# A change to a kernel

A Trainium2 kernel in Tile. Each change is traced through the code before it is run; then its result is given, and at the end why.

## The inputs

From the reference program:

~~~python
D_MODEL = 2048
BATCH = 1
SEQ = 512
DEPTH = 1
DEC_BATCH = 8
DEC_SEQ = 16
PAST_LEN = 512
CHUNK = 64
Q_BLOCK = 128
A_HEADS = 8
A_DK = 64
A_DV = 2 * A_DK
A_WIDTH = A_HEADS * A_DV
B_HEAD = 64
B_WIDTH = D_MODEL - A_WIDTH
B_HEADS = B_WIDTH // B_HEAD
W_RANK = 64
A_RANK = 64
G_RANK = 128
RW_COLS = 3 * B_WIDTH + W_RANK + A_RANK + G_RANK
RW_SPLITS = [B_WIDTH, 2 * B_WIDTH, 3 * B_WIDTH, 3 * B_WIDTH + W_RANK, 3 * B_WIDTH + W_RANK + A_RANK]
IN_COLS = 3 * A_WIDTH + RW_COLS
D_FF = 5632
FFN_CONV = 3
EPS = 1e-6
GN_EPS = 64e-5
kernel_name = 'hymba_diffattn_rwkv7_convffn_stream'
_first_inputs = setup_inputs
_narrow_inputs = setup_inputs
~~~

The reference program's inputs, by name, type and shape:

~~~text
x_prompt: float32 [1, 512, 2048]
x_sample: float32 [8, 16, 2048]
c_prompt: float32 [1, 2048]
c_sample: float32 [8, 2048]
cache_k: float32 [1, 8, 512, 8, 128]
cache_v: float32 [1, 8, 512, 8, 128]
state_wkv: float32 [1, 8, 16, 64, 64]
state_shift: float32 [1, 8, 3328]
state_ffn_conv: float32 [1, 8, 2, 11264]
w_ada: float32 [1, 2048, 12288]
b_ada: float32 [1, 12288]
g_pre_mix: float32 [1, 2048]
g_post_mix: float32 [1, 2048]
g_pre_ffn: float32 [1, 2048]
g_post_ffn: float32 [1, 2048]
w_in: float32 [1, 2048, 6400]
lam_q1: float32 [1, 64]
lam_k1: float32 [1, 64]
lam_q2: float32 [1, 64]
lam_k2: float32 [1, 64]
g_subln: float32 [1, 128]
mu_shift: float32 [1, 3328]
w0: float32 [1, 1024]
w_w2: float32 [1, 64, 1024]
a0: float32 [1, 1024]
w_a2: float32 [1, 64, 1024]
w_g2: float32 [1, 128, 1024]
k_k: float32 [1, 1024]
k_a: float32 [1, 1024]
r_k: float32 [1, 16, 64]
ln_x_w: float32 [1, 1024]
ln_x_b: float32 [1, 1024]
w_out: float32 [1, 2048, 2048]
w_up: float32 [1, 2048, 11264]
w_conv_ffn: float32 [1, 3, 11264]
w_down: float32 [1, 5632, 2048]
~~~

## The kernel

This version passes the check below. Parts that the changes do not touch are left out, as marked.

~~~python
import math
from contextlib import ExitStack
import concourse.bass as bass
import concourse.tile as tile
from concourse import mybir
from concourse._compat import with_exitstack
F32 = mybir.dt.float32
F16 = mybir.dt.float16
I32 = mybir.dt.int32
AF = mybir.ActivationFunctionType
ALU = mybir.AluOpType
AX = mybir.AxisListType
P = 128
D = 2048
KD = 16
TP = 512
NS = 8
TS = 16
T = TP + NS * TS
HN = ((0, 384), (384, 640))
HF = ((320, 640), (0, 320))
DFF = 5632
NPAIR = DFF // P
SECS = (6, 6, 6, 2, 6, 6, 6, 6)
HT = T // 2
NPE = 6
WS = 3
WF = 4
WH = 5
RING = 5
NE = 2
EPS = 1e-6
GN_EPS = 64e-5
SW = 64.0
SH = 16.0
INV = 1.0 / (SW * SH)
LAM_INIT = 0.8 - 0.6 * math.exp(-0.3 * 0)
C_DEC = math.exp(-0.5)
V_BADA = 0
V_GPM = 96
V_GPO = 112
V_GPF = 128
V_GPOF = 144
V_MU = 160
V_W0 = 186
V_A0 = 194
V_KK = 202
V_KA = 210
V_RK = 218
V_LNW = 226
V_LNB = 234
V_GSUB = 242
NV = V_GSUB + 1
C_BONE = 0
C_CEN = 128
C_MP = 256
C_MS = 320
C_SM = 384
C_DP = 386
C_DS = 450
C_SEL = 530
C_NEG = 539
C_LM = 795
C_E16 = 797
NC = 813
C_ID = NC
# ... lines 67 to 96 left out
class Interleave:
    SLACK = 0.4
    class Task:
        def __init__(self, gen, prio, t):
            self.gen, self.prio, self.t, self.want, self.held, self.send = gen, prio, t, None, [], None
    def __init__(self):
        self.on = False
        self.clk = 0.0
        self.eng = {"A": 0.0, "V": 0.0}
        self.cur = None
        self.tasks = []
        self.mk = None
        self.busy_pump = False
    def start(self, banks):
        self.on = True
        self.free_at = {b: 0.0 for b in banks}
        self.pinned = set()
    def off(self):
        self.on = False
    def pe(self, cost):
        self.clk += cost
        if self.cur:
            self.cur.t = self.clk + 0.2
    def op(self, e, cost):
        s = max(self.eng[e], self.cur.t if self.cur else self.clk)
        self.eng[e] = s + cost
        if self.cur:
            self.cur.t = self.eng[e] + 0.12
    def wait(self, us):
        if self.cur:
            self.cur.t = max(self.cur.t, self.clk) + us
    def spawn(self, gen, prio, t=None):
        if t is None:
            t = self.cur.t if self.cur else self.clk
        self.tasks.append(self.Task(gen, prio, t))
        self.tasks.sort(key=lambda z: z.prio)
    def take(self):
        b = min((b for b in self.free_at if b not in self.pinned), key=lambda b: self.free_at[b])
        self.pinned.add(b)
        return b
    def unpin(self, b):
        self.pinned.discard(b)
        self.free_at[b] = self.cur.t if self.cur else self.clk
    def ready(self, z, now):
        w = z.want
        if callable(w):
            return w()
        if z.t + self.SLACK > now:
            return False
        n = w[1] if isinstance(w, tuple) else (w or 0)
        return n <= sum(1 for b, t in self.free_at.items() if b not in self.pinned and t + self.SLACK <= now)
    def resume(self, z):
# ... lines 149 to 159 left out
        prev, self.cur = self.cur, z
# ... lines 161 to 167 left out
        z.held = []
        self.cur = prev
    def pump(self):
        if not self.on or self.cur:
            return
        go = True
        while go:
            go = False
            for z in list(self.tasks):
                if self.ready(z, self.clk):
                    self.resume(z)
                    go = True
                    break
    def step(self):
        assert self.tasks
        self.pump()
        self.clk += 0.1
    def drain(self, cond):
        while not cond():
            self.step()
@with_exitstack
def layer_kernel(ctx: ExitStack, tc: tile.TileContext, xT, cT, vecs, consts, lamv, wada1, wada2,
                 winT, lora, sshT, wkv0, ckT, cvN, woutT, wupT, wdnT, chist, cwT,
                 yT, kTo, vTo, wkvp, wkvs, shTo, cvo):
    nc = tc.nc
    uid = [0, 0]
    def nm(s):
        uid[0] += 1
        return f"{s}_{uid[0]}"
    S = Interleave()
    MUL, ADD, SUB = ALU.mult, ALU.add, ALU.subtract
    def free(o):
        n = 1
        for d in o.shape[1:]:
            n *= d
        return n
    def mm(out, lhsT, rhs, start, stop):
        nc.tensor.matmul(out, lhsT, rhs, start=start, stop=stop, skip_group_check=True)
        n = free(out)
        if rhs.dtype == F16:
            S.pe(n / 2400 + 0.002)
        else:
            m = out.shape[0]
            S.pe(max(64, n) * 4 / 2400 / (4 if m <= 32 else 2 if m <= 64 else 1) + 0.005)
    def act(out, in_, func, scale=1.0, bias=0.0, accum=None):
        if accum is None:
            nc.scalar.activation(out, in_, func, scale=scale, bias=bias)
        else:
            nc.scalar.activation(out, in_, func, scale=scale, bias=bias, accum_out=accum)
        S.op("A", free(out) * 0.833e-3 + 0.22)
    def tt(out, a, b, op):
        nc.vector.tensor_tensor(out, a, b, op)
        S.op("V", free(out) * 1.04e-3 + 0.07)
    def ts(out, a, s1, s2=None, op0=ALU.mult, op1=None):
        if op1 is None:
            nc.vector.tensor_scalar(out, a, s1, None, op0)
        else:
            nc.vector.tensor_scalar(out, a, s1, s2, op0, op1)
        S.op("V", free(out) * 0.55e-3 + 0.07)
    def stt(out, a, s, b, op0, op1):
        nc.vector.scalar_tensor_tensor(out, a, s, b, op0, op1)
        S.op("V", free(out) * 1.04e-3 + 0.07)
    def cpy(out, a, psum=False):
        nc.vector.tensor_copy(out, a)
        S.op("V", free(out) * (1.04e-3 if psum else 0.55e-3) + 0.07)
    def rec(out, a):
        nc.vector.reciprocal(out, a)
        S.op("V", free(out) * 6.5e-3 + 0.07)
    def rmax(out, a):
        nc.vector.reduce_max(out, a, axis=AX.X)
        S.op("V", free(a) * 1.04e-3 + 0.07)
    cp = ctx.enter_context(tc.tile_pool(name="cp", bufs=1))
    dr = ctx.enter_context(tc.tile_pool(name="dr", bufs=1, space=bass.MemoryType.DRAM))
    pp = ctx.enter_context(tc.tile_pool(name="pp", bufs=1, space=bass.MemoryType.PSUM))
    wp = ctx.enter_context(tc.tile_pool(name="wp", bufs=1))
    ap_ = ctx.enter_context(tc.tile_pool(name="ap", bufs=1))
    def bank(i):
        return pp.tile([P, 512], F32, tag=f"b{i}", name=nm("ps"))
    S.mk = bank
    class Rot:
        def __init__(self, ids):
            self.ids, self.i = ids, 0
        def __call__(self):
            b = bank(self.ids[self.i % len(self.ids)])
            self.i += 1
            return b
    ident = cp.tile([P, P], F32, name="ident")
    ones = cp.tile([P, P], F32, name="ones")
    ggm = cp.tile([P, KD, 9], F32, name="ggm")
    gsf = cp.tile([P, KD, 9], F32, name="gsf")
    shf = cp.tile([P, KD, 9], F32, name="shf")
    ggf = cp.tile([P, KD, 9], F32, name="ggf")
    mxd = [dr.tile([P, 2, T], F16, name=f"mxd{i}") for i in range(KD)]
    x1d = dr.tile([P, KD, T], F32, name="x1d")
    def split(hl, st, n):
        act(hl[:, 0, :n], st[:, :n], AF.Copy, scale=SW)
        stt(hl[:, 1, :n], st[:, :n], SW, hl[:, 0, :n], MUL, SUB)
    wpools = [(wp, WS)]
    def unit(src, n):
        st = wp.tile([P, 1024], F32, tag="ws", bufs=WS, name=nm("ws"))
        nc.sync.dma_start(st[:, :n], src)
        hl = wp.tile([P, 2, 1024], F16, tag="wh", bufs=WH, name=nm("wh"))
        split(hl, st, n)
        return hl
    def gstep(ps, it, rhs, n0, n1, first, last):
        hl, kk, k = it
        n = n1 - n0
        wh_, wl_ = hl[:, 0, kk * P:(kk + 1) * P], hl[:, 1, kk * P:(kk + 1) * P]
        rh, rl = rhs(k, 0, n0, n1), rhs(k, 1, n0, n1)
        mm(ps[:, :n], wh_, rh, first, False)
        mm(ps[:, :n], wh_, rl, False, False)
        mm(ps[:, :n], wl_, rh, False, last)
    def gemm(ps, order, rhs, n0, n1):
        for i, it in enumerate(order):
            gstep(ps, it, rhs, n0, n1, i == 0, i == len(order) - 1)
            S.pump()
    def rsqrt(out, src, pool, tag):
        shp = list(src.shape)
        y = pool.tile(shp, F32, tag=tag + "y", name=nm("rsy"))
        t = pool.tile(shp, F32, tag=tag + "t", name=nm("rst"))
        hx = pool.tile(shp, F32, tag=tag + "h", name=nm("rsh"))
        ts(t.bitcast(I32), src.bitcast(I32), 1, None, ALU.arith_shift_right)
        ts(y.bitcast(I32), t.bitcast(I32), -1, 0x5F3759DF, MUL, ADD)
        ts(hx, src, -0.5)
        for it in range(3):
            tt(t, y, y, MUL)
            tt(t, t, hx, MUL)
            stt(out if it == 2 else y, t, 1.5, y, ADD, MUL)
    def split_act(hl, src, n0, n1):
        act(hl[:, 0, n0:n1], src, AF.Copy)
        tt(hl[:, 1, n0:n1], src, hl[:, 0, n0:n1], SUB)
    def sv(ap2):
        return ap2.rearrange("p (s t) -> p s t", t=TS)
    def sb(v):
        return v.unsqueeze(2).broadcast_to([P, NS, TS])
    hT = ap_.tile([P, KD, 2, T], F16, tag="A", name="hT")
    def rh_h(k, part, n0, n1):
        return hT[:, k, part, n0:n1]
    START = (49, 48, 24, 32, 40)
    mix_pool = ctx.enter_context(ExitStack())
    mc = mix_pool.enter_context(tc.tile_pool(name="mc", bufs=1))
    cst = mc.tile([P, NC], F32, name="cst")
    vec = mc.tile([P, NV], F32, name="vec")
    cta = mc.tile([P, KD, 32], F32, name="cta")
    ssh = mc.tile([P, 26, NS], F32, name="ssh")
    sho = mc.tile([P, 26, 9], F32, name="sho")
    w0h = mc.tile([P, 8], F32, name="w0h")
    a0h = mc.tile([P, 8], F32, name="a0h")
    nkk_v = mc.tile([P, 8], F32, name="nkk_v")
    ka2 = mc.tile([P, 8], F32, name="ka2")
    kb2 = mc.tile([P, 8], F32, name="kb2")
    gsub = mc.tile([P, 1], F32, name="gsub")
    lam = mc.tile([P, 1], F32, name="lam")
    dpl = mc.tile([P, 64], F32, name="dpl")
    dsl = mc.tile([P, 80], F32, name="dsl")
    lpa = mix_pool.enter_context(tc.tile_pool(name="lpa", bufs=1))
    def ext_tile():
        return lpa.tile([P, 1 + TP + NS * (TS + 1)], F32, tag="ext", bufs=3, name=nm("ext"))
    def ext_s(e):
        return e[:, 1 + TP:].rearrange("p (s t) -> p s t", t=TS + 1)
    def ext_mix(pool, e, idx, tag):
        es = ext_s(e)
        x = pool.tile([P, T], F32, tag=tag, name=nm(tag))
# ... lines 331 to 342 left out
    with ExitStack() as sx:
        sp = sx.enter_context(tc.tile_pool(name="sp", bufs=1))
        cin = sp.tile([P, KD, 9], F32, name="cin")
        gsm = sp.tile([P, KD, 9], F32, name="gsm")
        shm = sp.tile([P, KD, 9], F32, name="shm")
        lam_in = sp.tile([P, 4, 64], F32, name="lam_in")
        xs = [sp.tile([P, T], F32, name=f"x_{j}") for j in range(KD)]
# ... lines 350 to 359 left out
        cth = sp.tile([P, KD, 9], F32, name="cth")
        act(cth, cin, AF.Tanh, scale=0.5)
        ts(cth, cth, 0.5, 0.5, MUL, ADD)
        tt(cta[:, :, 0:9], cth, cin, MUL)
        acc = sp.tile([P, T], F32, name="sqs")
        for j in range(KD):
            sq = acc if j == 0 else sp.tile([P, T], F32, tag="sq", bufs=3, name=nm("sq"))
# ... lines 367 to 372 left out
        ms = sp.tile([P, 5], F32, name="ms")
        rs = sp.tile([P, 5], F32, name="rs")
        ts(ms, stb[:, 0:5], 1.0 / D, EPS, MUL, ADD)
        rsqrt(rs, ms, sp, "rq")
        rb = sp.tile([P, T], F32, name="rb")
        for n0, n1 in HN:
# ... lines 379 to 382 left out
        b1 = sp.tile([P, KD], F32, name="b1")
        g16 = sp.tile([P, KD], F32, name="g16")
# ... lines 385 to 393 left out
        for j in range(KD):
# ... lines 395 to 398 left out
            for a in range(4):
                w = sp.tile([P, 1024], F32, tag="wa", bufs=8, name=nm("wa"))
# ... lines 401 to 404 left out
            asb = sp.tile([P, 256], F32, tag="asb", bufs=2, name=nm("asb"))
# ... lines 406 to 411 left out
            xn = sp.tile([P, T], F32, tag="xn", bufs=2, name=nm("xn"))
            tt(xn, xs[j], rb, MUL)
            hf = sp.tile([P, T], F32, tag="hf", bufs=2, name=nm("hf"))
            act(hf[:, 0:TP], xn[:, 0:TP], AF.Identity, scale=gsm[:, j, 0:1], bias=shm[:, j, 0:1])
            tt(sv(hf[:, TP:T]), sv(xn[:, TP:T]), sb(gsm[:, j, 1:9]), MUL)
            tt(sv(hf[:, TP:T]), sv(hf[:, TP:T]), sb(shm[:, j, 1:9]), ADD)
            split_act(hT[:, j], hf, 0, T)
            for n, ci in enumerate(START):
                hl, kk = units0[ci], j % 8
                wh_, wl_ = hl[:, 0, kk * P:(kk + 1) * P], hl[:, 1, kk * P:(kk + 1) * P]
                for r in range(2):
                    o = pbank[ci][:, 0:TP] if r == 0 else sbank[ci]
                    n0, n1 = (0, TP) if r == 0 else (TP, T)
                    first = j == 0 and (r == 0 or n == 0)
                    mm(o, wh_, rh_h(j, 0, n0, n1), first, False)
                    mm(o, wh_, rh_h(j, 1, n0, n1), False, False)
                    mm(o, wl_, rh_h(j, 0, n0, n1), False, j == KD - 1)
        ts(w0h, vec[:, V_W0:V_W0 + 8], 0.5)
        ts(a0h, vec[:, V_A0:V_A0 + 8], 0.5)
# ... lines 431 to 434 left out
        lpr = sp.tile([P, 2, 64], F32, name="lpr")
        lsm = sp.tile([P, 2], F32, name="lsm")
        tt(lpr, lam_in[:, 0:4:2, :], lam_in[:, 1:4:2, :], MUL)
        nc.vector.reduce_sum(lsm, lpr, axis=AX.X)
        act(lsm, lsm, AF.Exp)
        stt(lam, lsm[:, 0:1], LAM_INIT, lsm[:, 1:2], ADD, SUB)
        lco = sp.tile([P, 2], F32, name="lco")
        lam1 = sp.tile([P, 1], F32, name="lam1")
        ts(lam1, lam, -1.0, -1.0, MUL, ADD)
        for j in range(2):
            stt(lco[:, j:j + 1], cst[:, C_LM + j:C_LM + j + 1], lam1, ones[:, 0:1], MUL, ADD)
        ts(dpl, cst[:, C_DP:C_DP + 64], lco[:, 0:1])
        ts(dsl, cst[:, C_DS:C_DS + 80], lco[:, 1:2])
        for ci in START:
            e = ext_tile()
            act(e[:, 1:1 + TP], pbank[ci][:, 0:TP], AF.Copy, scale=INV)
            act(ext_s(e)[:, :, 1:TS + 1], sv(sbank[ci]), AF.Copy, scale=INV)
            first_ext[ci] = e
            if ci == 49:
                sg = ext_mix(lpa, e, ci - 24, "SG")
                act(sg, sg, AF.Tanh, scale=0.5)
                ts(sg, sg, 0.5, 0.5, MUL, ADD)
            elif ci == 48:
                tw = ext_mix(lpa, e, ci - 24, "TW")
                act(tw[0:64, :], tw[0:64, :], AF.Tanh)
    lp = mix_pool.enter_context(tc.tile_pool(name="lp", bufs=1, reuse_waits="tile"))
    man = ctx.enter_context(ExitStack())
    man.enter_context(tc.manual_schedule(engines={mybir.EngineType.PE}))
    S.start([2, 3, 4, 5, 6, 7])
    gb = Rot([0, 1])
    fl = set()
    def in_chunk(ci, evac):
        us = [unit(winT[ci, :, u * 1024:(u + 1) * 1024], 1024) for u in range(2)]
        order = [(us[k // 8], k % 8, k) for k in range(KD)]
        for h, (n0, n1) in enumerate(HN):
            ps = gb()
            gemm(ps, order, rh_h, n0, n1)
            evac(h, n0, n1, ps)
    def rw_in(ci):
        e = ext_tile()
        def ev(h, n0, n1, ps):
            if h == 0:
                act(e[:, 1:385], ps[:, 0:384], AF.Copy, scale=INV)
            else:
                act(e[:, 385:513], ps[:, 0:128], AF.Copy, scale=INV)
                act(ext_s(e)[:, :, 1:TS + 1], sv(ps[:, 128:256]), AF.Copy, scale=INV)
        in_chunk(ci, ev)
        return e
    HS = (slice(0, 64), slice(64, 128))
    HB = (slice(0, 32), slice(64, 96))
    HK = (slice(32, 64), slice(96, 128))
    HB16 = (slice(0, 16), slice(64, 80))
    NB = 10
    wrow = lp.tile([P, 20], F32, name="wrow")
    nc.vector.memset(wrow, 1.0)
    zer = lp.tile([P, T], F32, tag="pts", name="zer")
    nc.vector.memset(zer, 0.0)
    tds = [dr.tile([2 * NB, 32, 2, 32], F32, name=f"td{i}") for i in range(2)]
    for z in tds:
        nc.gpsimd.dma_start(z.rearrange("b (q t) u j -> (b q) (t u j)", q=4), zer[0:8 * NB, 0:512])
    v16 = lambda z: z.rearrange("p (b t) -> p b t", t=16)
    v32 = lambda z: z.rearrange("p (b t) -> p b t", t=32)
    segs = {}
    def on_halves(pst, fn):
        for (n0, n1), ps in zip(HN, pst):
            fn(ps[:, :n1 - n0], n0, n1)
    class Seg:
        def __init__(self):
            self.AR = lp.tile([P, NB, 64], F32, tag="AR", bufs=2, name=nm("AR"))
            self.GB = lp.tile([P, NB, 128], F32, tag="GB", bufs=2, name=nm("GB"))
            self.VT = lp.tile([P, NB, 64], F32, tag="VT", bufs=2, name=nm("VT"))
    def rwkv(c, er, ek, ev):
# ... lines 507 to 512 left out
        xv = ext_mix(lp, ev, 16 + c, "xv")
        fl.add(("ext", c))
        if c > 1:
            yield lambda: ("out", c - 2) in fl
        wl = lp.tile([P, 256], F32, tag="lora", bufs=2, name=nm("lora"))
        nc.sync.dma_start(wl, lora[c])
        L0 = lp.tile([P, T], F32, tag="L0", name=nm("L0"))
        L1 = lp.tile([P, T], F32, tag="L1", name=nm("L1"))
        th = lp.tile([P, T], F32, tag="th", name=nm("th"))
        nk = lp.tile([P, T], F32, tag="nk", name=nm("nk"))
        t2 = lp.tile([P, T], F32, tag="t2", name=nm("t2"))
        dcol = lp.tile([P, 24], F32, tag="dcol", bufs=2, name=nm("dcol"))
        bo = lp.tile([P, T], F32, tag="bo", bufs=2, name=nm("bo"))
        S.wait(3.0)
        pst = yield 2
        on_halves(pst, lambda ps, n0, n1: mm(ps, wl[0:64, 0:P], tw[0:64, n0:n1], True, True))
# ... lines 529 to 534 left out
        cur, nxt = L1, L0
# ... lines 536 to 543 left out
        act(Dc, L1, AF.Exp, scale=-0.5 * C_DEC)
        act(Rc, L1, AF.Exp, scale=0.5 * C_DEC)
# ... lines 546 to 548 left out
        sq = lp.tile([P, T], F32, tag="t2", name=nm("sq"))
# ... lines 550 to 557 left out
        act(t2, th, AF.Identity, scale=ka2[:, c:c + 1], bias=kb2[:, c:c + 1])
# ... lines 559 to 564 left out
        def bonus():
            pst = yield 2
            on_halves(pst, lambda ps, n0, n1: mm(ps, cst[:, C_BONE:C_BONE + P], t2[:, n0:n1], True, True))
            on_halves(pst, lambda ps, n0, n1: tt(bo[:, n0:n1], xv[:, n0:n1], ps, MUL))
            fl.add(("bonus", c))
        S.spawn(bonus(), 1)
        S.spawn(chain(c, wl, dcol, bo), 0)
        for s in range(2):
# ... lines 573 to 575 left out
            AR, GB, VT = sg_.AR, sg_.GB, sg_.VT
            BT = lp.tile([P, NB, 64], F32, tag="BT", name=nm("BT"))
# ... lines 578 to 599 left out
            gd = dr.tile([2 * NB, 32, 32], F32, tag="gd", bufs=2, name=nm("gd"))
# ... lines 601 to 632 left out
    def inverse(c, s, gd):
        GB, VT = segs[c, s].GB, segs[c, s].VT
        td = tds[s]
        S.wait(4.0)
        yield 0
        AU = lp.tile([4 * NB, 16, 16], F32, tag="AU", bufs=2, name=nm("AU"))
        TU = lp.tile([4 * NB, 2, 16, 16], F32, tag="TU", bufs=2, name=nm("TU"))
# ... lines 640 to 642 left out
        X = TU[:, 0]
        tuf = TU.rearrange("p u t j -> p (u t j)")
        nc.gpsimd.memset(tuf, 0.0)
        nc.gpsimd.memset(tuf[:, 0:256:17], 1.0)
        S.wait(4.0)
        yield 0
        for k in range(15):
            n, m = 15 - k, k + 1
            tm = lp.tile([4 * NB, 64], F32, tag="fs", bufs=2, name=nm("fs"))
# ... lines 652 to 656 left out
        for d in range(2):
            o = slice(16 * d, 16 * d + 16)
            for u in range(2):
                nc.sync.dma_start(td[:, o, u, o], TU[2 * NB * d:2 * NB * d + 2 * NB, u])
        S.wait(4.0)
        yield 0
        for h in range(2):
            nc.sync.dma_start(VT[HB[h]], td[NB * h:NB * h + NB].rearrange("b t u j -> t b (u j)"))
        S.wait(4.0)
        yield 0
        ps, = yield 1
        UT = lp.tile([P, NB, 16], F32, tag="UT", name=nm("UT"))
# ... lines 669 to 674 left out
        ps, = yield 1
# ... lines 676 to 690 left out
    def first(sg_, i, pc, rhs_s, w):
        N = 64 * w
        def vrep(h):
            v = sg_.VT[HK[h], i, :]
            return v if w == 1 else v.unsqueeze(1).broadcast_to([32, w, 64])
        for h in range(2):
            mm(pc[HB[h], 0:N], sg_.AR[HS[h], i, 0:32], rhs_s(h), True, False)
        for h in range(2):
            mm(pc[HK[h], 0:N], ident[HK[h], HK[h]], vrep(h), True, True)
        for h in range(2):
            mm(pc[HB[h], 0:N], sg_.GB[HK[h], i, 0:32], vrep(h), False, True)
    def streams(c, ys, dcol):
        sn = lp.tile([P, NS, 64], F32, tag="sn", name=nm("sn"))
# ... lines 704 to 706 left out
        GB, AR = sg_.GB, sg_.AR
        for q in range(4):
# ... lines 709 to 711 left out
            XV = lp.tile([P, 128], F32, tag="XVs", name=nm("XVs"))
# ... lines 713 to 731 left out
    def chain(c, wl, dcol, bo):
# ... lines 733 to 736 left out
        ys = lp.tile([P, T], F32, tag="ys", bufs=2, name=nm("ys"))
        S.spawn(streams(c, ys, dcol), 1)
        St = lp.tile([P, 64], F32, tag="S", bufs=3, name=nm("S"))
# ... lines 740 to 743 left out
        for b in range(16):
# ... lines 745 to 749 left out
            GB, AR = sg_.GB, sg_.AR
            pc, = yield 1
            first(sg_, i, pc, lambda h: St[HS[h], :], 1)
            XV = lp.tile([P, 64], F32, tag="XV", bufs=2, name=nm("XV"))
# ... lines 754 to 757 left out
            S2 = lp.tile([P, 64], F32, tag="S", bufs=3, name=nm("S"))
# ... lines 759 to 766 left out
        S.cur.t = max(S.cur.t, S.clk + 0.2)
# ... lines 768 to 777 left out
        sq = lp.tile([P, T], F32, tag="t3", name=nm("sqy"))
# ... lines 779 to 783 left out
        vs = lp.tile([P, 10], F32, tag="vs", name=nm("vs"))
        vr = lp.tile([P, 10], F32, tag="vr", name=nm("vr"))
        ts(vs, vp[:, 0:10], 1.0 / 64, GN_EPS, MUL, ADD)
        rsqrt(vr, vs, lp, "vq")
        for n0, n1 in HN:
# ... lines 789 to 794 left out
        act(ys, ys, AF.Identity, scale=vec[:, V_LNW + c:V_LNW + c + 1], bias=vec[:, V_LNB + c:V_LNB + c + 1])
# ... lines 796 to 800 left out
        hl = lp.tile([P, T], F32, tag="t3", name=nm("hl")).bitcast(F16).rearrange("p (u t) -> p u t", u=2)
# ... lines 802 to 804 left out
    qbd = [lp.tile([P, NS, 32], F32, name=f"qbd{i}") for i in range(2)]
    for z in qbd:
        nc.vector.memset(z, 0.0)
    def softmax(s_ps, n, pt, D_out, dmask, extra):
        mx = lp.tile([P, 2], F32, tag="mx", bufs=3, name=nm("mx"))
        sm = lp.tile([P, 2], F32, tag="sm", bufs=3, name=nm("sm"))
# ... lines 811 to 820 left out
        ts(D_out, dmask, sm[:, 0:1])
        S.wait(0.7)
    def sub_norm(osb, n, tag):
        ssq = lp.tile([P, n], F32, tag="ssq" + tag, name=nm("ssq"))
        rr = lp.tile([P, n], F32, tag="rr" + tag, name=nm("rr"))
        for i in range(n):
            jk = lp.tile([P, P], F32, tag="jk" + tag, name=nm("jk"))
# ... lines 828 to 831 left out
        for i in range(n):
            dg = lp.tile([P, P], F32, tag="dga" + tag, bufs=2, name=nm("dga"))
            ts(dg, ident, rr[:, i:i + 1])
            dgs.append(dg)
        S.wait(0.7)
        return dgs
    ring_src = [src for h in range(8) for g in range(2)
                for src in [ckT[h, 4 * g + i] for i in range(4)] + [cvN[h, g, k] for k in range(4)]]
    ring = []
    def ring_fill(n):
        if n < len(ring_src):
            z = lp.tile([P, 512], F32, tag="ckv", bufs=RING, name=nm("ckv"))
            src = ring_src[n]
            nc.sync.dma_start(z if len(src.shape) == 2 else z.rearrange("p (i d) -> p i d", d=P), src)
            ring.append((z, max(S.clk, S.cur.t if S.cur else 0.0) + 4.0))
    for n in range(RING):
        ring_fill(n)
    def attn_streams(h, qb, kT, vtk):
        osb = lp.tile([P, 2, P], F32, tag="osbs", name=nm("osbs"))
        for g in range(2):
# ... lines 852 to 863 left out
            nw = lp.tile([P, P], F32, tag="nw", name=nm("nw"))
            tt(nw, sp2[:, 0:P], cst[:, C_NEG + g * P:C_NEG + (g + 1) * P], ADD)
            pt = lp.tile([P, T], F32, tag="pts", name=nm("pts"))
            Dm = lp.tile([P, 80], F32, tag="Dms", name=nm("Dms"))
# ... lines 868 to 872 left out
            aT = lp.tile([P, 5, 80], F32, tag="aTs", name=nm("aTs"))
# ... lines 874 to 892 left out
        om = lp.tile([P, NS * TS], F32, tag="oms", name=nm("oms"))
        act(sv(om), tp[:, 0:256].rearrange("p (s t) -> p s t", t=32)[:, :, 0:16], AF.Copy, scale=gsub[:, 0:1])
        hl = lp.tile([P, 2, NS * TS], F16, tag="hls", name=nm("hls"))
# ... lines 896 to 898 left out
    def attn_prompt(h, g, osb, qT, kT, vtk):
        for q in range(g, 8, 2):
# ... lines 901 to 904 left out
            pt = lp.tile([P, 512], F32, tag=f"ptp{g}", name=nm("ptp"))
            Dm = lp.tile([P, 64], F32, tag=f"Dmp{g}", name=nm("Dmp"))
# ... lines 907 to 912 left out
            aT = lp.tile([P, 4, 64], F32, tag=f"aTp{g}", name=nm("aTp"))
# ... lines 914 to 925 left out
    def attn_prompt_end(h, osb):
        yield lambda: ("apq", h, 0) in fl and ("apq", h, 1) in fl
        om = ext_tile() if h == ALT else lp.tile([P, T], F32, tag="vT", name=nm("om"))
# ... lines 929 to 934 left out
        hl = lp.tile([P, TP], F32, tag="ptp0", name=nm("hlp")).bitcast(F16).rearrange("p (u t) -> p u t", u=2)
# ... lines 936 to 939 left out
    ALT = 6
    def attention(h, qb, qT, kT, vT):
        if h:
            yield lambda: attended(h - 1)
        vtk = lp.tile([P, 5, P], F32, tag="vtk", name=nm("vtk"))
# ... lines 945 to 949 left out
        osb = lp.tile([P, 4, P], F32, tag="osbp", name=nm("osbp"))
# ... lines 951 to 955 left out
    def attn_in(h):
# ... lines 957 to 959 left out
        else:
            qT = lp.tile([P, TP], F32, tag="qT", name=nm("qT"))
            kT = lp.tile([P, T], F32, tag="kT", name=nm("kT"))
            vT = lp.tile([P, T], F32, tag="vT", name=nm("vT"))
        def ev_q(hf, n0, n1, ps):
            if hf == 0:
                act(qT[:, 0:384], ps[:, 0:384], AF.Copy, scale=INV)
            else:
                act(qT[:, 384:512], ps[:, 0:128], AF.Copy, scale=INV)
                for m in range(2):
                    act(qb[HS[m], :, 16 * m:16 * m + 16], sv(ps[HS[m], 128:256]), AF.Copy, scale=INV)
        def ev_to(dst):
            def f(hf, n0, n1, ps):
                act(dst[:, n0:n1], ps[:, :n1 - n0], AF.Copy, scale=INV)
            return f
        in_chunk(16 + h, ev_to(vT))
        in_chunk(8 + h, ev_to(kT))
        in_chunk(h, ev_q)
        nc.gpsimd.dma_start(kTo[h], kT)
        nc.gpsimd.dma_start(vTo[h], vT)
        S.spawn(attention(h, qb, qT, kT, vT), 2)
    comps = [(0, ggm, V_GPO, "gt"), (1, shf, 0, "sh"), (2, gsf, V_GPF, "sc"), (3, ggf, V_GPOF, "gt")]
    def ada():
        for i, out, g_off, kind in comps:
            acc = lp.tile([P, 512], F32, tag="acc", name=nm("acc"))
            for k in range(KD):
                ws = []
                for u in range(2):
                    w = wp.tile([P, 1024], F32, tag="ws", bufs=WS, name=nm("wa"))
                    nc.sync.dma_start(w, wada2[i, k, u])
                    ws.append(w)
                S.wait(6.0)
                ab, = yield 1
                for u in range(2):
# ... lines 994 to 997 left out
                    cpy(acc, ab, psum=True)
                else:
                    tt(acc, acc, ab, ADD)
                S.wait(5.5)
                yield 0
            tp, = yield 1
            for s in range(4):
                mm(tp[:, s * P:(s + 1) * P], acc[:, s * P:(s + 1) * P], ident, True, True)
            src = tp.rearrange("p (s g i) -> p g s i", s=4, g=4)[:, :, :, 0:9]
            bb = vec[:, V_BADA + 16 * (i + 2):V_BADA + 16 * (i + 3)].rearrange("p (g s) -> p g s", s=4)
# ... lines 1008 to 1013 left out
            tt(out, out, vec[:, g_off:g_off + KD].unsqueeze(2).broadcast_to([P, KD, 9]), MUL)
        fl.add("ada")
    S.spawn(ada(), 3)
    S.spawn(rwkv(0, first_ext[24], first_ext[32], first_ext[40]), 0)
    nr, na = 1, 0
    while nr < 8 or na < 8:
        can_r = nr < 8 and ("ext", nr - 1) in fl
        can_a = na < min(8, nr) and (
            na == 0 or (("ext", 7) in fl if na == ALT else attended(na - 1 - (na == ALT + 1))))
        if can_r and (nr <= na + 1 or nr == na + 2 and not can_a):
# ... lines 1024 to 1029 left out
        else:
            S.step()
    S.drain(lambda: attended(6))
    mt = ap_.tile([P, KD, 2, T], F16, tag="A", name="mt")
    there = [k for k in range(KD) if ("out", k - 8) in fl or ("as", k) in fl and ("ap", k) in fl]
    KORD = there + [k for k in range(KD) if k not in there]
    NT = len(there)
    def rh_m(k, part, n0, n1):
        return mt[:, k, part, n0:n1]
    def out_units(j):
        us = [unit(woutT[j, :, u * 1024:(u + 1) * 1024], 1024) for u in range(2)]
        return [(us[k // 8], k % 8, k) for k in KORD]
    def load_mt(ks):
        for k in ks:
            nc.sync.dma_start(mt[:, k], mxd[k])
    load_mt(there)
    early = {}
    for j in range(NE):
        order = out_units(j)
        for hf in range(2):
            early[j, hf] = (order, None)
    for hf in range(2):
        n0, n1 = HF[hf]
# ... lines 1053 to 1061 left out
    load_mt(KORD[NT:])
    nc.gpsimd.dma_start(shTo, sho)
    mix_pool.close()
    hp = ctx.enter_context(tc.tile_pool(name="hp", bufs=1, reuse_waits="tile"))
    FB = hp.tile([P, 7, 8, 2, HT], F16, tag="B", name="FB")
    op_pool = ctx.enter_context(ExitStack())
    op = op_pool.enter_context(tc.tile_pool(name="op", bufs=1, reuse_waits="tile"))
    mo = op.tile([P, KD, T], F32, name="mo")
    class SumSq:
        def __init__(self, pool, tags=("qa", "sq", "rbt"), ps=None):
            self.pool, self.acc, self.tags, self.ps, self.n = pool, None, tags, ps, 0
        def add(self, src):
            first = self.acc is None and self.ps is None
            sq = self.pool.tile([P, HT], F32, tag=self.tags[not first], bufs=2, name=nm("sq"))
            act(sq, src, AF.Square)
            if self.ps is not None:
                return sq
            if first:
                self.acc = sq
            else:
                nc.gpsimd.tensor_tensor(self.acc, self.acc, sq, ADD)
        def sum(self, sq, first, last):
            for i in range(5):
                mm(self.ps[0:64, i:i + 1], sq[:, 64 * i:64 * i + 64], ones[:, 0:1], first and i == 0, last)
        def rstd(self, ps=None):
            if self.ps is None:
                self.ps = ps
                self.sum(self.acc, True, True)
            rs = self.pool.tile([64, 5], F32, tag="rs", bufs=2, name=nm("rs"))
            ms = self.pool.tile([64, 5], F32, tag="ms", bufs=2, name=nm("ms"))
            ts(ms, self.ps[0:64, 0:5], 1.0 / D, EPS, MUL, ADD)
            rsqrt(rs, ms, self.pool, "nq")
            return rs
        def rows(self, ps, rs):
            for i in range(5):
                mm(ps[:, 64 * i:64 * i + 64], rs[:, i:i + 1].broadcast_to([64, P]), ident[0:64, 0:64], True, True)
            rb = self.pool.tile([P, HT], F32, tag=self.tags[2], bufs=2, name=nm("rbt"))
            act(rb, ps[:, :HT], AF.Copy)
            return rb
    def gate_add(out, src, res, gg, n0, n1):
        p1 = min(n1, TP) - n0
        stt(out[:, 0:p1], src[:, 0:p1], gg[:, 0:1], res[:, 0:p1], MUL, ADD)
        if n1 > TP:
            tt(sv(src[:, p1:n1 - n0]), sv(src[:, p1:n1 - n0]), sb(gg[:, 1:9]), MUL)
            tt(out[:, p1:n1 - n0], src[:, p1:n1 - n0], res[:, p1:n1 - n0], ADD)
    def form(i, k, src):
        split_act(FB[:, i, k], src, 0, HT)
    def post_mix(hf, sums):
        n0, n1 = HF[hf]
        S.wait(2.0)
        yield 0
        ps, = yield 1
        rs = sums.rstd(ps)
        ps, = yield 1
        rb = sums.rows(ps, rs)
        yield 0
        if hf:
            pi, = yield ("pin", 1)
            sums = SumSq(op, ps=bank(pi))
        else:
            sums = SumSq(op)
        for j in range(KD):
            xt = op.tile([P, HT], F32, tag="xt", bufs=3, name=nm("xt"))
            nc.sync.dma_start(xt, xT[:, j, n0:n1])
            m = mo[:, j, n0:n1]
            tt(m, m, rb, MUL)
            gate_add(m, m, xt, ggm[:, j, :], n0, n1)
            nc.sync.dma_start(x1d[:, j, n0:n1], m)
            t0 = S.cur.t
            sq = sums.add(m)
            if hf:
                yield 0
                sums.sum(sq, j == 0, j == KD - 1)
            S.cur.t = t0
            if j % 2:
                yield 0
        S.wait(2.0)
        yield 0
        if hf:
# ... lines 1141 to 1144 left out
            rs = sums.rstd(ps)
        ps, = yield 1
        rb = sums.rows(ps, rs)
        for j in range(KD):
            m = mo[:, j, n0:n1]
            tt(m, m, rb, MUL)
            p1 = min(n1, TP) - n0
            act(m[:, 0:p1], m[:, 0:p1], AF.Identity, scale=gsf[:, j, 0:1], bias=shf[:, j, 0:1])
            if n1 > TP:
                z = sv(m[:, p1:])
                tt(z, z, sb(gsf[:, j, 1:9]), MUL)
                tt(z, z, sb(shf[:, j, 1:9]), ADD)
            if hf == 0:
                form(j // 8, j % 8, m)
        if hf:
            q = [[mo[:, j, a:b] for a, b in HF] for j in range(KD)]
            sub = nc.gpsimd.tensor_tensor
            for k in range(8):
                (b11, b12), (b21, b22) = q[k], q[8 + k]
                (sub if k % 2 else tt)(b11, b12, b11, SUB)
                form(3, k, b11)
            for k in range(8):
                (b11, b12), (b21, b22) = q[k], q[8 + k]
                sub(b12, b22, b12, SUB)
                form(5, k, b12)
            for k in range(8):
                form(2, k, q[8 + k][1])
            for k in range(8):
                (b11, b12), (b21, b22) = q[k], q[8 + k]
                sub(b22, b22, b11, SUB)
                form(4, k, b22)
            for k in range(8):
                (b11, b12), (b21, b22) = q[k], q[8 + k]
                sub(b21, b21, b22, SUB)
                form(6, k, b21)
        fl.add(("h2", hf))
    sums = [SumSq(op) for _ in HF]
    def out_done(j, hf, ps):
        n0, n1 = HF[hf]
        act(mo[:, j, n0:n1], ps[:, :HT], AF.Copy, scale=INV)
        sums[hf].add(mo[:, j, n0:n1])
    for hf, (n0, n1) in enumerate(HF):
        for j in range(NE):
            order, ps, pi = early[j, hf]
            for i, it in enumerate(order[NT:]):
                gstep(ps, it, rh_m, n0, n1, False, i == KD - NT - 1)
                S.pump()
            out_done(j, hf, ps)
            if pi is not None:
                S.free_at[pi] = S.eng["A"]
                S.pinned.discard(pi)
    for hf, (n0, n1) in enumerate(HF):
        nxt = out_units(NE)
        for j in range(NE, KD):
            order = nxt
            if j + 1 < KD:
                nxt = out_units(j + 1)
            ps = gb()
            gemm(ps, order, rh_m, n0, n1)
            out_done(j, hf, ps)
        S.spawn(post_mix(hf, sums[hf]), 1, S.eng["A"])
    def product(ps, hl, i, first, last):
        for k in range(8):
            gstep(ps, (hl, k, k), lambda k, part, n0, n1: FB[:, i, k, part, :], 0, HT, first and k == 0, last and k == 7)
            S.pump()
    def wload(ci, u):
        st = wtile()
        nc.sync.dma_start(st, wupT[ci, :, u * 1024:(u + 1) * 1024])
        return st
    def wsplit(st):
        hl = wp.tile([P, 2, 1024], F16, tag="wh", bufs=WH, name=nm("wh"))
        split(hl, st, 1024)
        return hl
    def wtile():
        uid[1] += 1
        pool, bufs = wpools[uid[1] % len(wpools)]
        return pool.tile([P, 1024], F32, tag="ws", bufs=bufs, name=nm("ws"))
    S.drain(lambda: ("h2", 0) in fl)
    ea = ap_.tile([P, NPE, 2, HT], F32, tag="A", name="ea")
    for m in range(NPE):
        for u in range(2):
            ps = gb()
            product(ps, wsplit(wload(m, u)), u, True, True)
            act(ea[:, m, u], ps[:, :HT], AF.Copy, scale=INV)
    S.drain(lambda: not S.tasks)
    man.close()
    S.off()
    op_pool.close()
    fp = ctx.enter_context(tc.tile_pool(name="fp", bufs=1, reuse_waits="tile"))
    wpools += [(fp, WF), (fp, WF), (wp, WS), (fp, WF), (wp, WS), (fp, WF)]
    cwv = fp.tile([P, 264], F32, name="cwv")
    nc.sync.dma_start(cwv, cwT)
    EW = 2 + TP + NS * (TS + 2)
    ZW = EW - 2
    fb = Rot([2, 3, 4, 5, 6, 7, 0, 1])
    PS = TP - HT
    def half(t):
        return fp.tile([P, HT], F32, tag=t, bufs=2, name=nm(t))
    def up_pair(m, e1, e2):
        def to_first(fn, e):
            fn(e[:, 2 + HT:2 + TP], slice(0, PS), lambda z: z)
            fn(e[:, 2 + TP:].rearrange("p (s t) -> p s t", t=TS + 2)[:, :, 2:TS + 2], slice(PS, HT), sv)
        a11, a21, a22 = wload(m, 0), wload(44 + m, 0), wload(44 + m, 1)
        s1, s2 = wtile(), wtile()
        a12 = wload(m, 1)
        if m < NPE:
            p1 = ea[:, m, 0]
            to_first(lambda o, r, v: nc.gpsimd.tensor_tensor(o, v(ea[:, m, 0, r]), v(ea[:, m, 1, r]), ADD), e1)
        else:
            p1 = half("p1")
            a = fb()
            product(a, wsplit(a11), 0, True, True)
            act(p1, a[:, :HT], AF.Copy, scale=INV)
        nc.gpsimd.tensor_tensor(s1, a21, a22, ADD)
        c = fb()
        product(c, wsplit(s1), 3, True, True)
        p5 = half("p5")
        act(p5, c[:, :HT], AF.Copy, scale=INV)
        nc.gpsimd.tensor_tensor(a21, a11, a21, SUB)
        d = fb()
        product(d, wsplit(a21), 5, True, True)
        tt(s2, s1, a11, SUB)
        b = fb()
        product(b, wsplit(s2), 4, True, True)
        q, t = half("q"), half("t")
        stt(q, b[:, :HT], INV, p1, MUL, ADD)
        stt(t, d[:, :HT], INV, q, MUL, ADD)
        tt(e2[:, 2:2 + HT], t, p5, ADD)
        if m >= NPE:
            product(a, wsplit(a12), 1, False, True)
            to_first(lambda o, r, v: act(o, v(a[:, r]), AF.Copy, scale=INV), e1)
        tt(a12, a12, s2, SUB)
        product(c, wsplit(a12), 2, False, True)
        stt(e1[:, 2:2 + HT], c[:, :HT], INV, q, MUL, ADD)
        product(d, wsplit(a22), 6, False, True)
        to_first(lambda o, r, v: stt(o, v(d[:, r]), INV, v(q[:, r]), MUL, ADD), e2)
    m0 = 0
    f = None
    for si, npair in enumerate(SECS):
        acts = []
        hist = fp.tile([P, 2, 6, 2 * NS], F32, tag="hist", bufs=1, name=nm("hist"))
        last2 = fp.tile([P, 2, 6, 2 * (NS + 1)], F32, tag="last2", bufs=1, name=nm("last2"))
        for gv in range(2):
            nc.sync.dma_start(hist[:, gv, 0:npair, :], chist[:, 44 * gv + m0:44 * gv + m0 + npair, :])
        for m in range(npair):
            es2 = []
            for gv in range(2):
                e = fp.tile([P, EW], F32, tag="fe", bufs=3, name=nm("fe"))
                nc.gpsimd.memset(e[:, 0:2], 0.0)
                es = e[:, 2 + TP:].rearrange("p (s t) -> p s t", t=TS + 2)
                nc.gpsimd.tensor_copy(es[:, :, 0:2], hist[:, gv, m, :].rearrange("p (s t) -> p s t", t=2))
                es2.append(e)
            up_pair(m0 + m, *es2)
            z = []
            for gv, e in enumerate(es2):
                ci = 44 * gv + m0 + m
                es = e[:, 2 + TP:].rearrange("p (s t) -> p s t", t=TS + 2)
                nc.gpsimd.tensor_copy(last2[:, gv, m, 0:2], e[:, TP:TP + 2])
                nc.gpsimd.tensor_copy(last2[:, gv, m, 2:].rearrange("p (s t) -> p s t", t=2),
                                      es[:, :, TS:TS + 2])
                zt = fp.tile([P, EW], F32, tag="z", bufs=3, name=nm("z"))
                cw = [cwv[:, 88 * j + ci:88 * j + ci + 1] for j in range(3)]
                zv = zt[:, 0:ZW]
                act(zv, e[:, 0:ZW], AF.Copy, scale=cw[0])
                stt(zv, e[:, 1:1 + ZW], cw[1], zv, MUL, ADD)
                stt(zv, e[:, 2:2 + ZW], cw[2], zv, MUL, ADD)
                z.append(zt)
            zg = z[0][:, 0:ZW]
            act(zg, zg, AF.Silu)
            stt(zg, zg, SH, z[1][:, 0:ZW], MUL, MUL)
            ah = fp.tile([P, 2, T], F16, tag="act", bufs=7, name=nm("act"))
            split_act(ah, z[0][:, 0:TP], 0, TP)
            zz = z[0][:, TP + 2:].rearrange("p (s t) -> p s t", t=TS + 2)[:, :, 0:TS]
            act(sv(ah[:, 0, TP:T]), zz, AF.Copy)
            tt(sv(ah[:, 1, TP:T]), zz, sv(ah[:, 0, TP:T]), SUB)
            acts.append(ah)
        for gv in range(2):
            nc.gpsimd.dma_start(cvo[:, 44 * gv + m0:44 * gv + m0 + npair, :], last2[:, gv, 0:npair, :])
        rh_a = lambda k, part, n0, n1: acts[k][:, part, n0:n1]
        def down_units(j):
            st = wtile()
            n = npair * P
            nc.sync.dma_start(st[:, :n], wdnT[j, :, m0 * P:m0 * P + n])
            hl = wp.tile([P, 2, 1024], F16, tag="wh", bufs=WH, name=nm("wh"))
            split(hl, st, n)
            return [(hl, k, k) for k in range(npair)]
        f = f or ap_.tile([P, KD, T], F32, tag="A", name="f")
# ... lines 1332 to 1341 left out
        else:
            x1 = hp.tile([P, KD, T], F32, tag="B", name="x1")
# ... lines 1344 to 1367 left out
    xT = asc(x.reshape(T, KD, P).transpose(2, 1, 0))
# ... lines 1369 to 1395 left out
    return dict(xT=xT, cT=cT, vecs=vecs, consts=make_consts(), lamv=lamv, wada1=wada1, wada2=wada2, winT=winT,
                lora=lora, sshT=sshT, wkv0=wkv0, ckT=ckT, cvN=cvN, woutT=woutT, wupT=wupT, wdnT=wdnT, chist=chist, cwT=cwT)
_OUTS = [("yT", (P, KD, T)), ("kTo", (8, P, T)), ("vTo", (8, P, T)), ("wkvp", (8, P, 64)),
# ... lines 1399 to 1415 left out
def kernel(**inputs):
# ... lines 1417 to 1424 left out
    for name, a in lay.items():
        arrays[f"in_{name}"] = a
        args.append(nc.dram_tensor(f"in_{name}", a.shape, _mybir.dt.from_np(a.dtype), kind="ExternalInput").ap())
    for name, shape in _OUTS:
        args.append(nc.dram_tensor(f"out_{name}", shape, _mybir.dt.float32, kind="ExternalOutput").ap())
# ... lines 1430 to 1434 left out
~~~

## The check

Each version is built for the chip and then run in the instruction-level simulator with its race detector on. The run must end, and the outputs must be finite and agree with the reference within bounds. A version can fail by a data race, a semaphore race, a deadlock, NaN or inf, wrong values, a read of memory that it has not written, or a refusal by the build. The simulator fills memory that was never written with NaN and refuses most reads of bytes that still belong to an earlier tile. Tile gives a tile its slot at its first write; tiles of one tag take their slots in the order in which the code first writes them, while other ready work may be reordered; a deadlock over slots is found when the kernel is built. The race detector takes semaphore waits and drains, with what follows from them, as order. Queue order serves between TensorE's matmuls and transposes, except in the row-tile case below; on another engine it does not order a compute instruction's write after an earlier compute instruction's read, whatever the distance. It also counts as data races, when nothing orders them, two engines on one PSUM bank and 32-partition quadrant, reads included; two matmuls from different row tiles of one tiling mode into one bank and quadrant; and two Pool instructions in which different Q7 cores both read or both write the same 16 partitions, the cores being counted from each operand's start partition. A wait on an engine's compute instruction covers its earlier compute instructions. Most reads of SBUF or PSUM bytes last written under another tensor's name are refused, padding included.

## Change 1, to the kernel above

~~~diff
--- before.py
+++ after.py
@@ -23,11 +23,11 @@
 NPAIR = DFF // P
 SECS = (6, 6, 6, 2, 6, 6, 6, 6)
 HT = T // 2
-NPE = 6
+NPE = 4
 WS = 3
 WF = 4
 WH = 5
-RING = 5
+RING = 4
 NE = 2
 EPS = 1e-6
 GN_EPS = 64e-5
@@ -214,7 +214,9 @@
             nc.scalar.activation(out, in_, func, scale=scale, bias=bias)
         else:
             nc.scalar.activation(out, in_, func, scale=scale, bias=bias, accum_out=accum)
-        S.op("A", free(out) * 0.833e-3 + 0.22)
+        S.op("A", free(out) * 0.838e-3 + 0.09)
+        if S.cur:
+            S.cur.t += 0.13
     def tt(out, a, b, op):
         nc.vector.tensor_tensor(out, a, b, op)
         S.op("V", free(out) * 1.04e-3 + 0.07)
@@ -463,6 +465,17 @@
     S.start([2, 3, 4, 5, 6, 7])
     gb = Rot([0, 1])
     fl = set()
+    tq = lpa.tile([P, 256], F32, name="tq")
+    tpb = bank(4)
+    nc.tensor.matmul(tpb[:, 0:128], ident, ident, start=True, stop=True)
+    nc.tensor.matmul(tpb[:, 128:256], ident, ident, start=True, stop=True)
+    nc.vector.transpose(out=tq[0:32, 0:256], in_=tpb[32:64, 0:256])
+    nc.vector.transpose(out=tq[32:64, 0:256], in_=tpb[96:128, 0:256])
+    nc.vector.transpose(out=tq[64:96, 0:128], in_=ident[0:32, 0:128])
+    nc.vector.transpose(out=tq[64:96, 128:256], in_=ident[64:96, 0:128])
+    nc.scalar.activation(tq[96:128, 0:128], tpb[0:32, 0:128], AF.Copy)
+    nc.scalar.activation(tq[96:128, 128:256], tpb[64:96, 0:128], AF.Copy)
+    nc.gpsimd.dma_start(yT[:, 0, 0:256], tq)
     def in_chunk(ci, evac):
         us = [unit(winT[ci, :, u * 1024:(u + 1) * 1024], 1024) for u in range(2)]
         order = [(us[k // 8], k % 8, k) for k in range(KD)]
@@ -998,7 +1011,7 @@
                     cpy(acc, ab, psum=True)
                 else:
                     tt(acc, acc, ab, ADD)
-                S.wait(5.5)
+                S.wait(3.0)
                 yield 0
             tp, = yield 1
             for s in range(4):
@@ -1108,6 +1121,12 @@
         split_act(FB[:, i, k], src, 0, HT)
     def post_mix(hf, sums):
         n0, n1 = HF[hf]
+        xts = []
+        def xload(j):
+            xts.append(op.tile([P, HT], F32, tag="xt", bufs=8, name=nm("xt")))
+            nc.sync.dma_start(xts[-1], xT[:, j, n0:n1])
+        for j in range(6):
+            xload(j)
         S.wait(2.0)
         yield 0
         ps, = yield 1
@@ -1121,12 +1140,13 @@
         else:
             sums = SumSq(op)
         for j in range(KD):
-            xt = op.tile([P, HT], F32, tag="xt", bufs=3, name=nm("xt"))
-            nc.sync.dma_start(xt, xT[:, j, n0:n1])
+            if j + 6 < KD:
+                xload(j + 6)
+            xt = xts.pop(0)
             m = mo[:, j, n0:n1]
             tt(m, m, rb, MUL)
             gate_add(m, m, xt, ggm[:, j, :], n0, n1)
-            nc.sync.dma_start(x1d[:, j, n0:n1], m)
+            nc.gpsimd.dma_start(x1d[:, j, n0:n1], m)
             t0 = S.cur.t
             sq = sums.add(m)
             if hf:
@@ -1145,39 +1165,59 @@
             rs = sums.rstd(ps)
         ps, = yield 1
         rb = sums.rows(ps, rs)
+        t0 = S.cur.t
+        if hf:
+            for k in range(8):
+                S.cur.t = t0
+                b11, b12, b22, c12, c22 = parts(k)
+                stt(b12, b12, gsf[:, k, 0:1], rb, MUL, MUL)
+                stt(b11, b12, c12, b11, ADD, SUB)
+                form(3, k, b11)
+            for k in range(8):
+                S.cur.t = t0
+                b11, b12, b22, c12, c22 = parts(k)
+                stt(b22, b22, gsf[:, 8 + k, 0:1], rb, MUL, MUL)
+                act(FB[:, 2, k, 0], b22, AF.Identity, bias=c22)
+                stt(FB[:, 2, k, 1], b22, c22, FB[:, 2, k, 0], ADD, SUB)
+            yield 0
+            fl.add(("h2", 1))
+            for k in range(8):
+                S.cur.t = t0
+                b11, b12, b22, c12, c22 = parts(k)
+                stt(b12, b22, dsh[:, k:k + 1], b12, ADD, SUB)
+                form(5, k, b12)
+                yield 0
+            for k in range(8):
+                S.cur.t = t0
+                b11, b12, b22, c12, c22 = parts(k)
+                stt(b22, b22, c22, b11, ADD, SUB)
+                form(4, k, b22)
+                yield 0
+            for k in range(8):
+                S.cur.t = t0
+                b21, b22 = mo[:, 8 + k, HF[0][0]:HF[0][1]], parts(k)[2]
+                nc.gpsimd.tensor_tensor(b21, b21, b22, SUB)
+                form(6, k, b21)
+                yield 0
+            return
         for j in range(KD):
+            S.cur.t = t0
             m = mo[:, j, n0:n1]
             tt(m, m, rb, MUL)
-            p1 = min(n1, TP) - n0
+            p1 = TP - n0
             act(m[:, 0:p1], m[:, 0:p1], AF.Identity, scale=gsf[:, j, 0:1], bias=shf[:, j, 0:1])
-            if n1 > TP:
-                z = sv(m[:, p1:])
-                tt(z, z, sb(gsf[:, j, 1:9]), MUL)
-                tt(z, z, sb(shf[:, j, 1:9]), ADD)
-            if hf == 0:
-                form(j // 8, j % 8, m)
-        if hf:
-            q = [[mo[:, j, a:b] for a, b in HF] for j in range(KD)]
-            sub = nc.gpsimd.tensor_tensor
-            for k in range(8):
-                (b11, b12), (b21, b22) = q[k], q[8 + k]
-                (sub if k % 2 else tt)(b11, b12, b11, SUB)
-                form(3, k, b11)
-            for k in range(8):
-                (b11, b12), (b21, b22) = q[k], q[8 + k]
-                sub(b12, b22, b12, SUB)
-                form(5, k, b12)
-            for k in range(8):
-                form(2, k, q[8 + k][1])
-            for k in range(8):
-                (b11, b12), (b21, b22) = q[k], q[8 + k]
-                sub(b22, b22, b11, SUB)
-                form(4, k, b22)
-            for k in range(8):
-                (b11, b12), (b21, b22) = q[k], q[8 + k]
-                sub(b21, b21, b22, SUB)
-                form(6, k, b21)
-        fl.add(("h2", hf))
+            z = sv(m[:, p1:])
+            tt(z, z, sb(gsf[:, j, 1:9]), MUL)
+            tt(z, z, sb(shf[:, j, 1:9]), ADD)
+            form(j // 8, j % 8, m)
+        S.cur.t = max(S.eng["A"], S.eng["V"])
+        yield 0
+        fl.add(("h2", 0))
+    def parts(k):
+        (a0, a1), (b0, b1) = HF
+        return mo[:, k, a0:a1], mo[:, k, b0:b1], mo[:, 8 + k, b0:b1], shf[:, k, 0:1], shf[:, 8 + k, 0:1]
+    dsh = op.tile([P, 8], F32, name="dsh")
+    tt(dsh, shf[:, 8:16, 0], shf[:, 0:8, 0], SUB)
     sums = [SumSq(op) for _ in HF]
     def out_done(j, hf, ps):
         n0, n1 = HF[hf]
@@ -1219,13 +1259,31 @@
         uid[1] += 1
         pool, bufs = wpools[uid[1] % len(wpools)]
         return pool.tile([P, 1024], F32, tag="ws", bufs=bufs, name=nm("ws"))
+    ea = ap_.tile([P, NPE, 4, HT], F32, tag="A", name="ea")
+    first_half = [(m, u, gv) for m in range(NPE) for u in range(2) for gv in range(2)]
+    loads = [(44 * gv + m, u) for m, u, gv in first_half] * 2
+    hls, pg = [], {}
+    def next_unit():
+        if loads:
+            hls.append(wsplit(wload(*loads.pop(0))))
+        return hls.pop(0)
+    hls.append(wsplit(wload(*loads.pop(0))))
     S.drain(lambda: ("h2", 0) in fl)
-    ea = ap_.tile([P, NPE, 2, HT], F32, tag="A", name="ea")
-    for m in range(NPE):
-        for u in range(2):
-            ps = gb()
-            product(ps, wsplit(wload(m, u)), u, True, True)
-            act(ea[:, m, u], ps[:, :HT], AF.Copy, scale=INV)
+    for m, u, gv in first_half:
+        if u == 0:
+            pg[gv] = gb()
+        ps = pg[gv]
+        product(ps, next_unit(), u, u == 0, True)
+        act(ea[:, m, 2 * gv + u], ps[:, :HT], AF.Copy, scale=INV)
+    S.drain(lambda: ("h2", 1) in fl)
+    for m, u, gv in first_half:
+        if u == 0:
+            pg[gv] = gb()
+        ps = pg[gv]
+        product(ps, next_unit(), 3 - u, u == 0, u == 1)
+        if u:
+            c = ea[:, m, 2 * gv]
+            stt(c, ps[:, :HT], INV, c, MUL, ADD)
     S.drain(lambda: not S.tasks)
     man.close()
     S.off()
@@ -1244,17 +1302,18 @@
         def to_first(fn, e):
             fn(e[:, 2 + HT:2 + TP], slice(0, PS), lambda z: z)
             fn(e[:, 2 + TP:].rearrange("p (s t) -> p s t", t=TS + 2)[:, :, 2:TS + 2], slice(PS, HT), sv)
+        if m < NPE:
+            for e, z in ((e1, 0), (e2, 2)):
+                to_first(lambda o, r, v: nc.gpsimd.tensor_copy(o, v(ea[:, m, z + 1, r])), e)
+                nc.gpsimd.tensor_copy(e[:, 2:2 + HT], ea[:, m, z])
+            return
         a11, a21, a22 = wload(m, 0), wload(44 + m, 0), wload(44 + m, 1)
         s1, s2 = wtile(), wtile()
         a12 = wload(m, 1)
-        if m < NPE:
-            p1 = ea[:, m, 0]
-            to_first(lambda o, r, v: nc.gpsimd.tensor_tensor(o, v(ea[:, m, 0, r]), v(ea[:, m, 1, r]), ADD), e1)
-        else:
-            p1 = half("p1")
-            a = fb()
-            product(a, wsplit(a11), 0, True, True)
-            act(p1, a[:, :HT], AF.Copy, scale=INV)
+        p1 = half("p1")
+        a = fb()
+        product(a, wsplit(a11), 0, True, True)
+        act(p1, a[:, :HT], AF.Copy, scale=INV)
         nc.gpsimd.tensor_tensor(s1, a21, a22, ADD)
         c = fb()
         product(c, wsplit(s1), 3, True, True)
@@ -1270,9 +1329,8 @@
         stt(q, b[:, :HT], INV, p1, MUL, ADD)
         stt(t, d[:, :HT], INV, q, MUL, ADD)
         tt(e2[:, 2:2 + HT], t, p5, ADD)
-        if m >= NPE:
-            product(a, wsplit(a12), 1, False, True)
-            to_first(lambda o, r, v: act(o, v(a[:, r]), AF.Copy, scale=INV), e1)
+        product(a, wsplit(a12), 1, False, True)
+        to_first(lambda o, r, v: act(o, v(a[:, r]), AF.Copy, scale=INV), e1)
         tt(a12, a12, s2, SUB)
         product(c, wsplit(a12), 2, False, True)
         stt(e1[:, 2:2 + HT], c[:, :HT], INV, q, MUL, ADD)
~~~

### Trace

1. The hunks in order.
 - Constants: `NPE` 6 to 4, `RING` 5 to 4 (slots of tag "ckv").
 - `act`: only the cost model's numbers change.
 - New `tq` in `lpa`; `tpb = bank(4)`; two matmuls, four VectorE transposes, two ScalarE copies, one DMA to `yT[:, 0, 0:256]`.
 - `ada`: one model wait, 5.5 to 3.0.
 - `post_mix`: tag "xt" 3 to 8 slots with prefetch; the `x1d` store moves to GpSimd; forms 2 to 6 are rewritten through `parts` and `dsh`.
 - `ea` becomes [P, 4, 4, HT]; two product passes use `gb` banks 0 and 1.
 - `up_pair` returns early for `m < NPE`.

2. The `tq` block: are all its bytes written before the DMA? Rows 0:32 and 32:64 get 256 columns each from the first two transposes. Rows 64:96 get 0:128 and 128:256 from `ident`. Rows 96:128 get both halves from ScalarE. All 128 x 256 are covered. `tpb` is written in columns 0:256 on all 128 partitions by two matmuls with `start=True`; the second clears bits only, and nothing accumulates afterwards.

3. Do two engines meet in bank 4? VectorE reads partitions 32:64 and 96:128; ScalarE reads 0:32 and 64:96. The quadrants are disjoint, and Tile adds the waits after the matmuls. The Trainium skill's PSUM page allows different quadrants of one bank at once. VectorE's 32x32 transpose takes [32, 256] as eight blocks; each has one input, so no pair of SBUF inputs in differing quadrants arises. Outputs are fp32 in SBUF. PSUM slot b4 is taken at the first matmul after any earlier tile of that tag is released, and the `START` evacuations that could hold it are traced earlier.

4. Does junk in `yT` survive? The real store of `yT` is in left-out lines; it comes at the kernel's end, over the same columns. Is the early DMA ordered before it? `tq` lies in `lpa`, behind about 9 KiB of `mc` and 13 KiB of ext, SG and TW. `FB` takes 71,680 bytes after `mix_pool.close()`, from the same base, so its bytes cover `tq`. The write of `FB` there must wait for the release of `tq`, that is for the DMA's completion, and every later product depends on `FB`. The final store follows.

5. `RING` and space. The ring gives back 2048 bytes in `lp` and `tq` takes 1024 in `lpa`. The consumer lines of the ring are left out; `ring_fill` and `bufs` use the same constant, so four initial loads meet four slots.

 The `op` phase is close, so it is added in bytes: `FB` 71,680; `mo` 40,960; "xt" 8 x 1280 = 10,240; qa, sq and rbt 7,680; tag "A" 40,960; `wp` 3 x 4096 + 5 x 4096 = 32,768; `cp` 3,328; small tiles about 256. The sum is 207,872, against about 208 KiB. It fits by about 5,000.

6. Prefetch slots. Six loads come first; at trip j=0 `xload(6)` makes seven live, at j=9 `xload(15)` again seven, and from j=10 none. Eight slots suffice, and in a half's loop the last read of tile n-8 is traced before tile n's load. Could half 1's six loads meet half 0 mid-loop? Half 0 is spawned before 14 chunks of 48 matmuls, about 90 µs in the model; its whole chain costs about 40 to 50 µs. Half 0 is through first. `x1d` is a Tile DRAM tile, and the store's read of `m` before the later `tt(m, m, rb, MUL)` is tracked whichever queue issues it.

7. The algebra of half 1. `HF[1]` is (0, 320), all prompt, so the scale is `gsf[:, j, 0:1]` and the shift `shf[:, j, 0:1]`. With s12 and s22 the scaled values without shift:
 - form 3: s12 + c12 - h11 = h12 - h11, as before.
 - form 2: high part s22 + c22 rounded, low part the remainder, as `split_act` does.
 - form 5: s22 + (c22 - c12) - s12 = h22 - h12; `dsh` is `shf[8+k] - shf[k]`, matching.
 - form 4: s22 + c22 - b11, with b11 already h12 - h11, as before.
 - form 6: b21 minus that new b22, as before.
 
 b22 keeps its unshifted value until form 4, so no form reads a shifted value twice.

8. Is `shf` written before `dsh`? `ada` uses `acc` in `lp` and `vec` in `mc`; both go with `mix_pool.close()`, which precedes `dsh`. The drain that finishes `ada` would stand in left-out lines; the printed closing of its pools demands that it be finished there. `parts` is defined after `post_mix` but before any spawn.

9. `("h2", 1)` is set before forms 5, 4 and 6. Who reads early? Pass two calls `product(ps, next_unit(), 3 - u, ...)`: indices 3 and 2 only, both traced by then. Indices 4 to 6 are read in `up_pair`, after `S.drain(lambda: not S.tasks)`. No early read.

10. The weight queue. `loads` holds 32 entries; one is split before the drain and 31 calls append one and pop one; the 32nd only pops. Entry n matches (m, u, gv) n in both passes. Two splits at most await use, against five "wh" slots; each "ws" is released by its own split.

11. PSUM in pass one. m=0: gv 0 takes bank 0, gv 1 bank 1; u=0 starts, ScalarE copies a11·h11, u=1 adds without start. Nothing else starts a group in these banks, since tasks take 2 to 7, so the bits stay set. The second matmul group waits for the copy because Tile tracks that bank. Result: `ea[:, m, 2*gv]` is the partial, `ea[:, m, 2*gv+1]` the sum over both halves of K. m=3 ends on the same two banks.

 Pass two: a11·(h12 - h11) + a12·h22, plus the partial, gives a11·h12 + a12·h22. That is columns 0:320.

12. `up_pair` for m=0..3: `to_first` copies slice (0, 192) and 128 stream columns from index z+1, then 320 columns from z; z=0 for e1, 2 for e2. Widths: 192 = 512 - 320, 128 = 8 x 16. The lambda runs at once, so the loop's z is right. Pairs 4 and 5 take the ordinary path, where `a` and `p1` always exist now. `ea` and `f` share tag "A": in section 0 `f` is written after all six pairs, later than the last read of `ea`. `mt`, the earlier tenant, is last read by the out GEMMs, traced before `ea`'s first write.

13. The model's costs move the trace order of tasks, the banks that tasks take and, through `there`, the order of K in the out GEMMs; Tile builds its waits from the traced order, and slot needs checked above do not rest on it beyond step 6's margin.

14. The forecast is a pass. The riskiest new access is the store of `tq` into `yT`; the reuse of its bytes by `FB` closes it. What remains is the unseen ring consumer and the build's acceptance of the PSUM-source transposes.

Verdict before the run: it passes the check (chance of passing: 77 in 100).

### Result

The version passed the check.

## Why change 1 passed

A near version read memory that it had not written, or went out of bounds:

~~~text
RuntimeError: Attempt to read data for psum tensor ps_3468_21263 (id: 1104) accessed memory that's potentially conflicting with
  - ps_3462_21201 (line 245, id: 1102)
~~~

From that version to this one (the hunks that bear on the fault; 7 others are left out):

~~~diff
--- before.py
+++ after.py
@@ -1229,5 +1263,5 @@
     first_half = [(m, u, gv) for m in range(NPE) for u in range(2) for gv in range(2)]
     loads = [(44 * gv + m, u) for m, u, gv in first_half] * 2
-    hls = []
+    hls, pg = [], {}
     def next_unit():
         if loads:
@@ -1237,10 +1271,14 @@
     S.drain(lambda: ("h2", 0) in fl)
     for m, u, gv in first_half:
-        ps = bank(gv)
+        if u == 0:
+            pg[gv] = gb()
+        ps = pg[gv]
         product(ps, next_unit(), u, u == 0, True)
         act(ea[:, m, 2 * gv + u], ps[:, :HT], AF.Copy, scale=INV)
     S.drain(lambda: ("h2", 1) in fl)
     for m, u, gv in first_half:
-        ps = bank(gv)
+        if u == 0:
+            pg[gv] = gb()
+        ps = pg[gv]
         product(ps, next_unit(), 3 - u, u == 0, u == 1)
         if u:
~~~

The place most easily broken is the sum carried over `u`. For one `gv`, `product(ps, next_unit(), u, u == 0, True)` starts the group only at `u == 0`; at `u == 1` it adds to what the bank holds, with a ScalarE `act` read in between. That is sound only while both products name the same tile. `if u == 0: pg[gv] = gb()` and `ps = pg[gv]` keep it one tile, and pass two does the same.

The near version called `ps = bank(gv)` on every trip, so the `u == 1` product went without start into a newly named tile, over bytes last written under the earlier name. Its message names two `ps` tensors, `ps_3468` and `ps_3462`. Each trip makes three names (the bank, then "ws" and "wh" in `next_unit`), so six numbers apart fits the same `gv` two trips on. The pair in the message is thus likely the `u` = 0 and `u` = 1 tiles; which instruction made the read is not printed.

The deciding rule is the check's: most reads of bytes last written under another tensor's name are refused. The skill's PSUM page adds that a matmul without `first_mm` accumulates where the bit is set. The near version on a chip is not run.

The trace in hindsight. The forecast was right. Step 11 decided it: bank, start flag and partial sum per `gv` are followed correctly, but it argues from the has_written bits and never states that `pg[gv]` keeps one tensor name, the thing the near run failed on. Step 5's total recounts to 207,872 bytes, and step 10's 32 entries and 31 appends hold. Step 11's bank numbers rest on the parity of `gb`, partly left out; step 6's 40 to 50 µs is an estimate; steps 4, 5 and 8 lean on the unseen `yT` store, the ring consumer and a drain. The pass settles, for build and simulator, the doubts over the ring and the PSUM-source transposes.

To carry over. When a PSUM accumulation is split over loop trips, with a read between its parts, check that every product without start writes the very tile object that the start product wrote, not a fresh tile of the same bank.
